# A change to a kernel

A Trainium2 kernel in raw Bass. Each change is traced through the code before it is run; then its result is given, and at the end why.

## The inputs

From the reference program:

~~~python
D_MODEL = 1024
BATCH = 1
SEQ = 256
DEPTH = 4
DEC_BATCH = 8
DEC_SEQ = 8
PAST_LEN = 2048
PAGE_SIZE = 128
N_MIXERS = 4
EPS = 1e-6
CHUNK = 128
D_A = D_MODEL
A_GROUPS = 8
A_GDIM = D_A // A_GROUPS
POOL_WINDOWS = (2, 4, 8, 16)
POOL_GROUPS = len(POOL_WINDOWS)
POOL_GDIM = D_MODEL // POOL_GROUPS
POOL_BUF = max(POOL_WINDOWS) - 1
D_C = D_MODEL
CONV_WIDTH = 31
CONV_BUF = CONV_WIDTH - 1
GDN_HEADS = 8
GDN_DK = 128
GDN_DV = 128
GDN_CONV = 4
GDN_BUF = GDN_CONV - 1
GDN_QKV = GDN_HEADS * (2 * GDN_DK + GDN_DV)
GDN_CHUNK = 64
D_FF = 2816
FFN_CONV = 3
FFN_BUF = FFN_CONV - 1
N_A = (DEPTH + 3) // 4
N_B = (DEPTH + 2) // 4
N_C = (DEPTH + 1) // 4
N_D = DEPTH // 4
kernel_name = 'hybrid_chunkmlp_pool_conformer_gdn_step'
F32 = jnp.float32
~~~

The reference program's inputs, by name, type and shape:

~~~text
x_prompt: float32 [1, 256, 1024]
x_sample: float32 [8, 8, 1024]
state_pool: float32 [1, 8, 15, 1024]
state_conv: float32 [1, 8, 30, 1024]
state_gdn_conv: float32 [1, 8, 3, 3072]
state_gdn_S: float32 [1, 8, 8, 128, 128]
state_ffn_conv: float32 [4, 8, 2, 2816]
norm_mix_g: float32 [4, 1024]
norm_ffn_g: float32 [4, 1024]
norm_final_g: float32 [1024]
a_w_in: float32 [1, 1024, 2048]
a_b_in: float32 [1, 2048]
a_ln_g: float32 [1, 1024]
a_ln_b: float32 [1, 1024]
a_w_s: float32 [1, 8, 128, 128]
a_b_s: float32 [1, 8, 128]
a_w_out: float32 [1, 1024, 1024]
b_w_grp: float32 [1, 4, 256, 256]
b_scale: float32 [1, 1024]
c_w_pw1: float32 [1, 1024, 2048]
c_b_pw1: float32 [1, 2048]
c_w_dw: float32 [1, 31, 1024]
c_b_dw: float32 [1, 1024]
c_ln_g: float32 [1, 1024]
c_ln_b: float32 [1, 1024]
c_w_pw2: float32 [1, 1024, 1024]
c_b_pw2: float32 [1, 1024]
d_w_qkv: float32 [1, 1024, 3072]
d_w_conv: float32 [1, 4, 3072]
d_w_ab: float32 [1, 1024, 16]
d_dt_bias: float32 [1, 8]
d_a_log: float32 [1, 8]
d_w_g: float32 [1, 1024, 1024]
d_o_norm_g: float32 [1, 128]
d_w_out: float32 [1, 1024, 1024]
f_w_up: float32 [4, 1024, 5632]
f_w_dw: float32 [4, 3, 2816]
f_b_dw: float32 [4, 2816]
f_w_down: float32 [4, 2816, 1024]
~~~

## The kernel

This version passes the check below. Parts that the changes do not touch are left out, as marked.

~~~python
from contextlib import ExitStack
import concourse.bass as bass
from concourse import mybir
F32 = mybir.dt.float32
F32R = mybir.dt.float32r
ACT = mybir.ActivationFunctionType
ALU = mybir.AluOpType
P = 128
D = 1024
KT = D // P
SEQ, NB, DEC = 256, 8, 8
NT = SEQ + NB * DEC
DEPTH = 4
DFF = 2816
FT = DFF // P
# ... lines 16 to 18 left out
ARENA = 10984
CONVW = 31
PETAPS = 14
POOLW = (2, 4, 8, 16)
CHUNK = 64
CHUNKS = SEQ // CHUNK
TW = 3 * P
# ... lines 26 to 29 left out
FW, PW, CW, QW = padded(2), padded(15), padded(30), padded(3)
def _columns():
    at, out = 0, {}
# ... lines 33 to 38 left out
COL, NCOL = _columns()
# ... lines 40 to 47 left out
START, _u = {}, 0
for _n, _l, _c, _w in PHASES:
    START[_n, _l] = _u
    _u += _c
UNITS = _u
def cols_of(u):
    for n, l, c, w in PHASES:
        if START[n, l] <= u < START[n, l] + c:
            return w or down_cols(u - START[n, l])
    return 0
# ... lines 58 to 63 stand in the diff
    return h + SEQ
class Steps:
    def __init__(self, eng, sem):
        self.eng, self.sem, self.n, self.off = eng, sem, 0, 0
    def mark(self, ins):
        ins.then_inc(self.sem, 1)
        self.n += 1
    def wait(self, but=0):
        self.eng.wait_ge(self.sem, self.off + (self.n - but))
    def enter(self, b, first, per):
        self.at, self.per = self.n, per
        self.off = b * per
        self.n -= first * per
    def leave(self, first, count):
        self.n += first * self.per
        assert self.n - self.at == self.per, (self.n - self.at, self.per)
        self.n += (count - 1) * self.per
        self.off = 0
def trunk_kernel(nc, t, out, layers=DEPTH):
    ctx = ExitStack()
    with ctx:
        def sb(name, shape, dt=F32):
            return ctx.enter_context(nc.sbuf_tensor(name, shape, dt))
        def sem(name):
            return ctx.enter_context(nc.semaphore(name))
        bank = [ctx.enter_context(nc.psum_tensor(f"bank{i}", [P, 512], F32)) for i in range(8)]
        acc = bank[:4]
        stat = bank[4]
        mixb = bank[5:8]
        raw = [sb(f"raw{i}", [P, UNIT]) for i in range(SLOTS)]
        whi = [sb(f"whi{i}", [P, UNIT], F32R) for i in range(SLOTS)]
# ... lines 95 to 100 stand in the diff
        Hh_spare = nc.alloc_sbuf_tensor_at("Hh_spare", [P, spare], F32, offset=nc.sbuf_base - 4 * spare)
        Hl = sb("Hl", [P, FT * NT], F32R)
        Hl_spare = nc.alloc_sbuf_tensor_at("Hl_spare", [P, spare], F32, offset=nc.sbuf_base - 4 * spare)
        par = sb("par", [P, NCOL])
        R = sb("R", [P, NT])
        sd = sb("sd", [P, NT])
        ssq = sb("ssq", [P, NT])
        sq = [sb(f"sq{i}", [P, TW]) for i in range(2)]
        hbuf = [sb(f"hbuf{i}", [P, NT]) for i in range(2)]
        tmp = [sb(f"tmp{i}", [P, NT]) for i in range(2)]
        tmb = [sb(f"tmb{i}", [P, NT]) for i in range(2)]
# ... lines 112 to 116 left out
        ones = sb("ones", [P, P])
        ident = sb("ident", [P, P])
        eps = sb("eps", [P, 1])
        M = sb("M", [P, ARENA])
        raw_full = [sem(f"raw_full{i}") for i in range(SLOTS)]
        hi_ready, lo_ready, unit_done = sem("hi_ready"), sem("lo_ready"), sem("unit_done")
        half_ready = sem("half_ready")
        evac = sem("psum_evacuated")
        g_hi, g_ready = sem("g_hi"), sem("g_ready")
        sq_ready, ssq_ready = sem("sq_ready"), sem("ssq_ready")
        stat_done, std_ready = sem("stat_done"), sem("std_ready")
        h_mid, h_hi, h_ready = sem("h_mid"), sem("h_hi"), sem("h_ready")
# ... lines 129 to 131 left out
        consts = sem("consts")
        dve_steps = sem("dve_steps")
        ln_sum, ln_stat, ln_std = sem("ln_sum"), sem("ln_stat"), sem("ln_std")
        gelu_done = sem("gelu_done")
        v_ready, vT_done, vtok_ready, mixed = sem("v_ready"), sem("vT_done"), sem("vtok_ready"), sem("mixed")
# ... lines 137 to 142 stand in the diff
        conv_taps, tanh_ready, silu_ready = sem("conv_taps"), sem("tanh_ready"), sem("silu_ready")
        l2sq_ready, l2sums = sem("l2sq_ready"), sem("l2sums")
        qk_ready, qk_hist, qk_tail = sem("qk_ready"), sem("qk_history"), sem("qk_tail")
# ... lines 146 to 156 left out
        y_ready, y_stored, fout, stored = sem("y_ready"), sem("y_stored"), sem("fout"), sem("stored")
        def col(name, i=0):
            at = COL[name] + i if isinstance(i, int) else i + COL[name]
            return par[:, at:at + 1] if isinstance(at, int) else par[:, bass.ds(at, 1)]
        def tile_of(buf, m, width=NT):
            return buf[:, m * width:(m + 1) * width] if isinstance(m, int) else buf[:, bass.ds(m * width, width)]
        def prompt(ap):
            return ap[:, 0:SEQ]
        def sample(ap, b=NB):
            return ap[:, SEQ:NT].rearrange("p (b t) -> p b t", b=b)
        def in_pad(ap, h, first, n):
            at = padded_at(h)
            return ap[:, at:at + NB * (h + DEC)].rearrange("p (b t) -> p b t", b=NB)[:, :, first:first + n]
        def tails(ap, h):
            return ap[:, SEQ - DEC:SEQ - DEC + (NB + 1) * (h + DEC)].rearrange("p (b t) -> p b t", b=NB + 1)[:, :, DEC:DEC + h]
        V3, U3 = M[:, 0:KT * NT], M[:, KT * NT:2 * KT * NT]
        at = 2 * KT * NT
        wsT = M[:, at:at + 1024]
# ... lines 175 to 184 stand in the diff
        diag = [M[:, 7296 + i * PETAPS * P:7296 + (i + 1) * PETAPS * P] for i in range(2)]
        room = [[M, 0, ARENA], [Hh_spare, 0, spare], [Hl_spare, 0, spare]]
# ... lines 187 to 205 left out
        VN = two(CHUNKS * P)
# ... lines 207 to 218 left out
        ftq = [stat[:, 0:QW], mixb[1][:, 0:QW]]
# ... lines 220 to 222 left out
        zeroed = [a[:, NT:TW] for a in (kh + vf)] + VN + VNs + [G1, RW, sq[0][:, NT:TW], sq[1][:, NT:TW]] \
            + [f[:, 0:3] for f in fpad]
# ... lines 225 to 231 stand in the diff
            return ap.rearrange("p (n t) -> p n t", n=3)
        def bcast(ap, n, w):
            return ap.rearrange("p (n t) -> p n t", n=1).to_broadcast([P, n, w])
        def sampled(ap, n=DEC):
            return ap.rearrange("p (b t) -> p b t", b=NB)
# ... lines 237 to 240 left out
        NORMS = 2 * layers
# ... lines 242 to 244 left out
        def _(sp):
            sp.dma_start(par[:, :], t["par"]).then_inc(par_in, 16)
            sp.dma_start(X[:, :], t["x"]).then_inc(x_in, 16)
# ... lines 248 to 302 left out
            for name, l, n, w in phases:
# ... lines 304 to 340 left out
                if name == "f_up" and l == 2:
# ... lines 342 to 345 left out
                    for m in range(KT):
                        z = tile_of(zpad, m, CW)
                        sp.dma_start(out["conv_p"][m], z[:, SEQ:SEQ + 30]).then_inc(stored, 16)
                        sp.dma_start(out["conv_s"][m], in_pad(z, 30, DEC, 30)).then_inc(stored, 16)
# ... lines 350 to 355 left out
                if name == "f_up":
                    if l == 0:
                        sp.wait_ge(unit_done, START["f_up", 0] + 1)
                        sp.dma_start(out["chunk_v"], V3.rearrange("p (m t) -> p m t", t=NT)[:, :, 128:NT])\
                            .then_inc(stored, 16)
                        if layers > 1:
# ... lines 362 to 368 stand in the diff
                            for m in range(KT):
                                sp.dma_start(in_pad(tile_of(zpad, m, CW), 30, 0, 30), t["c_st"][m])\
                                    .then_inc(conv_in, 16)
                if name == "f_down":
                    sp.wait_ge(tail_ready, (l + 1) * FT)
                    sp.dma_start(out["ffn"][l], fnew[:, 0:FT * 18]).then_inc(fout, 16)
            for m in range(KT):
                sp.wait_ge(y_ready, m + 1)
                sp.dma_start(out["y"][:, m * NT:(m + 1) * NT], tile_of(X, m)).then_inc(y_stored, 16)
            sp.wait_ge(y_stored, 16 * KT)
            sp.wait_ge(fout, 16 * layers)
            sp.wait_ge(stored, 16 * (1, 2, 18, GDN_STORED)[layers - 1])
        @block.gpsimd
        def _(pool):
            pool.memset(ones[:, :], 1.0).then_inc(consts, 1)
            pool.memset(eps[:, :], EPS).then_inc(consts, 1)
            pool.memset(ident[:, :], 0.0).then_inc(consts, 1)
            pool.wait_ge(consts, 3)
            pool.affine_select(out=ident[:, :], in_=ident[:, :], compare_op=ALU.not_equal, fill=1.0,
                               base=0, pattern=[[-1, P]], channel_multiplier=1).then_inc(consts, 1)
            for i in range(2):
                pool.memset(fpad[i][:, :], 0.0).then_inc(consts, 1)
            def split_lo(u, k, w):
                pool.wait_ge(hi_ready, u + 1)
                if not isinstance(u, int) or u >= SLOTS:
                    pool.wait_ge(unit_done, u - (SLOTS - 1))
                half = w // P // 2 * P
                pool.tensor_tensor(wlo[k][:, 0:half], raw[k][:, 0:half], whi[k][:, 0:half].bitcast(F32),
                                   ALU.subtract).then_inc(half_ready, 1)
                pool.tensor_tensor(wlo[k][:, half:w], raw[k][:, half:w], whi[k][:, half:w].bitcast(F32),
                                   ALU.subtract).then_inc(lo_ready, 1)
# ... lines 400 to 411 left out
            def gdn_pair(b):
# ... lines 413 to 427 left out
                for x in range(2):
                    h = b * 2 + x
                    pool.wait_ge(sv_done, h + 1)
                    last = sampled(eg[x][:, SEQ:NT])[:, :, DEC - 1:DEC].to_broadcast([P, NB, P])
                    pool.tensor_tensor(sampled(SS[x]), sampled(SS[x]), last, ALU.mult).then_inc(sdec_ready, 1)
                for x in range(2):
                    h = b * 2 + x
                    pool.wait_ge(vns_ready, h + 1)
# ... lines 436 to 441 stand in the diff
                    for k in range(4):
                        split_lo(k, k, w)
                    first = 1
                    pool.wait_ge(mix_in, 48)
                    for ap, width in ((wsT, 128), (wbd, 64)):
                        v = ap.rearrange("p (g i) -> p g i", i=width)
                        pool.affine_select(out=v, in_=v, compare_op=ALU.is_ge, fill=0.0, base=0,
                                           pattern=[[0, KT], [1, width]], channel_multiplier=-1)\
                            .then_inc(consts, 1)
                if name == "d_out":
                    first = 1
                if name == "d_vg":
# ... lines 454 to 458 left out
                    continue
                if name == "c_pw1":
                    pool.wait_ge(par_in, 16)
                    conv_body(0)
# ... lines 463 to 468 stand in the diff
                if name == "d_ab":
                    pool.wait_ge(stored, 16 * 18)
# ... lines 471 to 482 stand in the diff
            def unit(u, k, hh, hl, dst, tiles, start=True, stop=True, ready=None):
                pe.wait_ge(hi_ready, u + 1)
                pe.wait_ge(half_ready, u + 1)
                for n, kt in enumerate(tiles):
                    if n == len(tiles) // 2:
                        pe.wait_ge(lo_ready, u + 1)
                    if ready:
                        pe.wait_ge(ready[0], ready[1] + kt + 1)
                    h, lo = tile_of(hh, kt), tile_of(hl, kt)
                    wh, wl = whi[k][:, n * P:(n + 1) * P], wlo[k][:, n * P:(n + 1) * P]
                    nc.tensor.matmul(dst, wh, h, start=start and n == 0, stop=False)
                    nc.tensor.matmul(dst, wh, lo, start=False, stop=False)
                    ins = nc.tensor.matmul(dst, wl, h, start=False, stop=stop and n == len(tiles) - 1)
                ins.then_inc(unit_done, 1)
            def in_unit(u, k, ready=None):
                if not isinstance(u, int) or u > 2:
                    pe.wait_ge(evac, u - 2)
                unit(u, k, Gh, Gl, acc[k][:, 0:NT], range(KT), ready=ready)
            def norm_stat(e):
                pe.wait_ge(ssq_ready, KT * (e + 1))
                if e == 0:
                    pe.wait_ge(consts, 1)
                nc.tensor.matmul(stat[:, 0:NT], ones[:, :], ssq[:, :], start=True, stop=True).then_inc(stat_done, 1)
            def ln_stat_sum(n):
                pe.wait_ge(ln_sum, n)
# ... lines 508 to 514 stand in the diff
            def more_bodies(name, l, first, end):
                u0 = START[name, l]
                with pe.Fori(first, end) as b:
                    for k in range(4):
                        in_unit(b * 4 + (u0 + k), k)
            def out_phase(name, l, tiles_of):
                u0, h0 = START[name, l], htile(l, False)
                for m in range(KT):
                    pe.wait_ge(evac, u0 + m - 2)
                    unit(u0 + m, m % 4, Hh, Hl, acc[m % 4][:, 0:NT], tiles_of(m), ready=(h_ready, h0))
            def down_phase(l):
                u0, h0 = START["f_down", l], htile(l, True)
                def out_tile(u, i, free, ready=None):
                    pe.wait_ge(evac, free)
                    for q, (a, z) in enumerate(PARTS):
# ... lines 530 to 539 stand in the diff
                down_phase(l)
            first_body("a_in", 0, 0)
            for k in range(4):
                in_unit(4 + k, k)
            in_unit(8, 0)
            in_unit(9, 1)
# ... lines 546 to 551 left out
            pe.wait_ge(consts, 8)
            def v_transposes(g):
# ... lines 554 to 556 left out
                v, dst = tile_of(V3, g), mixb[g % 2]
                nc.tensor.transpose(dst[:, 0:128], v[:, 0:128], ident[:, :])
                nc.tensor.transpose(dst[:, 128:256], v[:, 128:256], ident[:, :])
                nc.tensor.transpose(dst[0:64, 256:384], v[:, 256:320], ident[:, :]).then_inc(vT_done, 1)
            def position_mix(g):
# ... lines 562 to 564 left out
                vt, w, dst = vtok[g % 2], wsT[:, g * 128:(g + 1) * 128], mixb[2]
# ... lines 566 to 571 left out
                if g + 1 < KT:
                    v_transposes(g + 1)
                position_mix(g)
# ... lines 575 to 582 stand in the diff
                def conv_taps_of(m, i):
                    pe.wait_ge(z_ready, m + 1)
                    pe.wait_ge(diag_ready, m + 1)
                    if not isinstance(m, int) or m >= 2:
                        pe.wait_ge(conv_read, m - 1)
                    z, at = tile_of(zpad, m, CW), padded_at(30)
                    zs = z[:, at:at + NB * 38].rearrange("p (b t) -> p b t", b=NB)
                    for part in range(2):
                        for n in range(PETAPS):
                            k = DVETAPS + n
                            src = zs[:, :, k:k + DEC] if part else z[:, k:k + SEQ]
                            dst = sample(mixb[i]) if part else prompt(mixb[i])
# ... lines 595 to 601 stand in the diff
                in_unit(u0 + 3, 3)
                conv_taps_of(0, 0)
                with pe.Fori(1, 4) as b:
# ... lines 605 to 611 left out
                out_phase("c_pw2", 2, lambda m: range(KT))
                ffn(2)
            if layers > 3:
# ... lines 615 to 621 stand in the diff
                    pe.wait_ge(l2sq_ready, n + 1)
                    for c in range(3):
                        at = n + 16 * c
                        dst = mixb[0][:, at:at + 1] if isinstance(at, int) else mixb[0][:, bass.ds(at, 1)]
                        ins = nc.tensor.matmul(dst, sq[i][:, c * P:(c + 1) * P], ones[:, 0:1], start=True, stop=True)
                    ins.then_inc(l2sums, 1)
                def turn(dst, src, n=3, w=P):
                    for c in range(n):
                        ins = nc.tensor.transpose(dst[0:w, c * P:(c + 1) * P], src[:, c * w:(c + 1) * w], ident[:, :])
                    return ins
                u0 = START["d_qk", 3]
                for k in range(4):
                    in_unit(u0 + k, k)
                    if k == 0:
                        pe.wait_ge(ab_v, G_READY)
                        turn(mixb[1], G1).then_inc(ab_t, 1)
# ... lines 638 to 778 left out
        def _(act):
            def split_hi(u, full, k, w):
# ... lines 781 to 783 left out
                nc.scalar.activation(whi[k][:, 0:w], raw[k][:, 0:w], ACT.Copy).then_inc(hi_ready, 1)
            def ahead(u0, b, k, w, body=4):
                s = (k + 2) % 4
                if isinstance(b, int):
                    u = u0 + body * b + k + 2
                    if u < LAST:
                        split_hi(u, 16 * (u // 4 + 1), s, cols_of(u))
                else:
                    split_hi(b * body + (u0 + k + 2), b * (4 * body) + 16 * ((u0 + k + 2) // 4 + 1), s,
                             w or down_cols(k + 2))
# ... lines 794 to 796 left out
            def hidden_hi(t_, kt, i):
                act.wait_ge(h_mid, t_ + 1)
                separate(kt)
                nc.scalar.activation(tile_of(Hh, kt), hbuf[i][:, :], ACT.Copy).then_inc(h_hi, 1)
            def residual(e, m, i, x_ready, value):
                act.wait_ge(x_ready, value)
# ... lines 803 to 809 stand in the diff
            def std(done, value, ready):
                act.wait_ge(done, value)
                nc.scalar.activation(sd[:, :], stat[:, 0:NT], ACT.Sqrt, scale=1.0 / D,
                                     bias=eps[:, 0:1]).then_inc(ready, 1)
            def history(j, i):
                nc.scalar.activation(in_pad(fpad[i], 2, 0, 2), tile_of(fst, j, 16).rearrange("p (b t) -> p b t", b=NB),
                                     ACT.Copy).then_inc(hist_ready, 1)
            def gate_hi(t_, kt, i):
                act.wait_ge(h_mid, t_ + 1)
                separate(kt)
                nc.scalar.activation(tile_of(Hh, kt), mixb[i][:, 0:NT], ACT.Copy).then_inc(h_hi, 1)
            def up_body(l, b, first=False, last=False):
                u0, h0 = START["f_up", l], htile(l, True)
                for i in range(2):
# ... lines 824 to 832 left out
                    nc.scalar.activation(mixb[i][:, 0:FW - 2], mixb[i][:, 0:FW - 2], ACT.Silu,
                                         bias=col("f", j * 4 + (l * FT * 4 + 3))).then_inc(sil_ready, 1)
                    new = tile_of(fnew, j, 18).rearrange("p (b t) -> p b t", b=NB + 1)
                    nc.scalar.activation(new, tails(fpad[i], 2), ACT.Copy).then_inc(tail_ready, 1)
                    if not last:
                        history(j + 2, i)
            def down_body(l, b):
                u0 = START["f_down", l]
                for i in range(2):
# ... lines 842 to 847 stand in the diff
                history(1, 1)
                up_body(l, 0, True)
                with act.Fori(1, 10) as b:
                    up_body(l, b)
# ... lines 852 to 857 stand in the diff
            def out_phase(name, l, split=0):
                u0 = START[name, l]
                for m in range(KT):
                    if m >= split:
                        ahead(u0, 0, m, 0)
                    residual(2 * l + 1, m, m % 2, evac, u0 + m + 1)
            act.wait_ge(par_in, 16)
            act.wait_ge(consts, 2)
# ... lines 866 to 869 left out
            for n in range(16):
# ... lines 871 to 873 left out
                act.wait_ge(evac, n + 1)
                nc.scalar.activation(tile_of(V3 if n < 8 else U3, n % 8), tmp[n % 2][:, :],
                                     ACT.Gelu_apprx_tanh, bias=col("a_b", (8 + n) % 16)).then_inc(gelu_done, 1)
            std(ln_stat, 2, ln_std)
            for g in range(KT):
# ... lines 879 to 882 left out
                nc.scalar.activation(vtok[g % 2][0:64, 256:384], mixb[g % 2][0:64, 256:384], ACT.Copy)\
                    .then_inc(vtok_ready, 1)
                if g >= 1:
                    hidden_hi(g - 1, g - 1, (g - 1) % 2)
            hidden_hi(7, 7, 1)
# ... lines 888 to 897 stand in the diff
                def glu_body(b, first=False):
                    for i in range(2):
                        m = b * 2 + i
                        ahead(u0, b, 2 * i, UNIT)
                        if first and i == 0:
                            std(stat_done, 5, std_ready)
                        ahead(u0, b, 2 * i + 1, UNIT)
                        act.wait_ge(evac, b * 4 + (u0 + 2 * i + 2))
                        separate(m)
                        nc.scalar.activation(tmb[i][:, :], tmb[i][:, :], ACT.Sigmoid,
                                             bias=col("c_b1", m * 2 + 1)).then_inc(sig_ready, 1)
# ... lines 909 to 913 left out
                for m in range(KT):
                    h0 = htile(2, False)
# ... lines 916 to 922 left out
            if layers > 3:
# ... lines 924 to 992 left out
                def gdn_pair(b):
# ... lines 994 to 1017 left out
                    for x in range(2):
                        act.wait_ge(osum_done, b * 2 + (x + 1))
                        nc.scalar.activation(sq[x][:, 0:NT], bank[4 * x + 2][:, 0:NT], ACT.Sqrt, scale=1.0 / P,
                                             bias=eps[:, 0:1]).then_inc(osd_ready, 1)
# ... lines 1022 to 1027 left out
                act.wait_ge(stored, 16 * GDN_STORED)
# ... lines 1029 to 1031 left out
        def _(dve):
            S = Steps(dve, dve_steps)
            vec = nc.vector
            def hidden_lo(t_, kt, i):
                dve.wait_ge(h_hi, t_ + 1)
# ... lines 1037 to 1043 stand in the diff
                                             op1=ALU.subtract).then_inc(g_ready, 1)
                dve.wait_ge(sq_ready, m + (e * KT + 1))
                if first:
                    vec.tensor_copy(ssq[:, :], sq[i][:, 0:NT]).then_inc(ssq_ready, 1)
                else:
                    dve.wait_ge(ssq_ready, m + e * KT)
                    vec.tensor_tensor(ssq[:, :], ssq[:, :], sq[i][:, 0:NT], ALU.add).then_inc(ssq_ready, 1)
            def factor(ready, value):
                dve.wait_ge(ready, value)
                S.mark(vec.reciprocal(R[:, :], sd[:, :]))
                S.wait()
            def gate_lo(t_, kt, i):
                dve.wait_ge(h_hi, t_ + 1)
                vec.tensor_tensor(tile_of(Hl, kt), mixb[i][:, 0:NT], tile_of(Hh, kt).bitcast(F32),
                                  ALU.subtract).then_inc(h_ready, 1)
# ... lines 1059 to 1083 left out
                u0, h0 = START["f_up", l], htile(l, True)
# ... lines 1085 to 1097 left out
            def down_body(l, b, first=False):
                u0 = START["f_down", l]
                for i in range(2):
                    m = b * 2 + i
                    dve.wait_ge(unit_done, b * 8 + (u0 + 4 * i + 4))
                    vec.tensor_tensor(tile_of(X, m), acc[i][:, 0:NT], tile_of(X, m), ALU.add).then_inc(evac, 4)
                    residual(2 * l + 2, m, i, first and i == 0)
# ... lines 1105 to 1117 left out
            def out_phase(name, l, add):
                u0 = START[name, l]
                for m in range(KT):
                    dve.wait_ge(unit_done, u0 + m + 1)
                    add(m, acc[m % 4][:, 0:NT], tile_of(X, m)).then_inc(evac, 1)
                    residual(2 * l + 1, m, m % 2, m == 0)
# ... lines 1124 to 1167 left out
            for g in range(KT):
# ... lines 1169 to 1175 left out
                if g >= 1:
                    S.wait()
# ... lines 1178 to 1180 left out
                vec.tensor_tensor(sample(tmp[g % 2]), sample(mixb[2]),
                                  bs[:, 0:DEC].rearrange("p (n t) -> p n t", n=1).to_broadcast([P, NB, DEC]),
                                  ALU.add).then_inc(mix_read, 1)
                dve.wait_ge(mix_read, g + 1)
                if g >= 2:
                    dve.wait_ge(h_ready, g - 1)
                vec.tensor_tensor(hbuf[g % 2][:, :], tmp[g % 2][:, :], tile_of(U3, g), ALU.mult).then_inc(h_mid, 1)
                hidden_lo(g, g, g % 2)
# ... lines 1189 to 1238 stand in the diff
                        u = b * 4 + (u0 + 2 * i)
                        dve.wait_ge(unit_done, u + 1)
                        if not first:
                            dve.wait_ge(z_ready, m - 1)
                        vec.tensor_tensor(tmp[i][:, :], acc[2 * i][:, 0:NT], R[:, :], ALU.mult).then_inc(evac, 1)
                        dve.wait_ge(unit_done, u + 2)
                        vec.tensor_tensor(tmb[i][:, :], acc[2 * i + 1][:, 0:NT], R[:, :], ALU.mult).then_inc(evac, 1)
# ... lines 1246 to 1250 left out
                        vec.scalar_tensor_tensor(out=zs[:, :, 30:38], in0=sample(tmp[i]), scalar=col("c_b1", m * 2),
                                                 in1=sample(tmb[i]), op0=ALU.add, op1=ALU.mult).then_inc(z_ready, 1)
                        dve.wait_ge(z_ready, m + 1)
                        S.wait()
# ... lines 1255 to 1520 left out
                vec.scalar_tensor_tensor(out=x, in0=x, scalar=col("gain", 8 * KT + m), in1=R[:, :],
                                         op0=ALU.mult, op1=ALU.mult).then_inc(y_ready, 1)
# ... lines 1523 to 1541 left out
    inv = np.zeros((4, 16), np.float32)
    for g, w in enumerate(POOLW):
        inv[g] = 1.0 / np.minimum(np.arange(16) + 1, w)
# ... lines 1545 to 1560 left out
    par = np.zeros((P, NCOL), np.float32)
# ... lines 1562 to 1642 left out
~~~

## The check

Each version is built for the chip and then run in the instruction-level simulator with its race detector on. The run must end, and the outputs must be finite and agree with the reference within bounds. A version can fail by a data race, a semaphore race, a deadlock, NaN or inf, wrong values, a read of memory that it has not written, or a refusal by the build. The simulator fills memory that was never written with NaN and refuses most reads of bytes that still belong to an earlier tile. The race detector takes semaphore waits and drains, with what follows from them, as order. Queue order serves between TensorE's matmuls and transposes, except in the row-tile case below; on another engine it does not order a compute instruction's write after an earlier compute instruction's read, whatever the distance. It also counts as data races, when nothing orders them, two engines on one PSUM bank and 32-partition quadrant, reads included; two matmuls from different row tiles of one tiling mode into one bank and quadrant; and two Pool instructions in which different Q7 cores both read or both write the same 16 partitions, the cores being counted from each operand's start partition. A wait on an engine's compute instruction covers its earlier compute instructions. Most reads of SBUF or PSUM bytes last written under another tensor's name are refused, padding included.

## Change 1, to the kernel above

~~~diff
--- before.py
+++ after.py
@@ -58,6 +58,8 @@
 def down_cols(k):
     a, b = PARTS[k % 4]
     return (b - a) * P
+def gains(e):
+    return KT * (e - (e > 2))
 def htile(layer, ffn):
     return layer * (KT + FT) + (KT if ffn else 0)
 def padded_at(h):
@@ -95,6 +97,7 @@
         wlo = [sb(f"wlo{i}", [P, UNIT], F32R) for i in range(SLOTS)]
         X = sb("X", [P, KT * NT])
         Gh = sb("Gh", [P, KT * NT], F32R)
+        Gf = nc.alloc_sbuf_tensor_at("Gf", [P, KT * NT], F32, offset=nc.sbuf_base - 4 * KT * NT)
         Gl = sb("Gl", [P, KT * NT], F32R)
         Hh = sb("Hh", [P, FT * NT], F32R)
         spare = (FT - KT) * NT
@@ -137,6 +140,10 @@
         mix_read = sem("mix_read")
         sig_ready, z_ready, ca_done = sem("sig_ready"), sem("z_ready"), sem("ca_done")
         conv_in, pool_in = sem("conv_in"), sem("pool_in")
+        band_steps, band_ready, band_scaled = sem("band_steps"), sem("band_ready"), sem("band_scaled")
+        x_turned, xT_ready, p_turned, pT_ready = sem("x_turned"), sem("xT_ready"), sem("p_turned"), sem("pT_ready")
+        colsum_done, colstd_ready = sem("colsum_done"), sem("colstd_ready")
+        r_ready, pool_state = sem("r_ready"), sem("pool_state")
         diag_ready, conv_done, conv_read = sem("diag_ready"), sem("conv_done"), sem("conv_read")
         gdn_in, rows_stored, rows_in = sem("gdn_in"), sem("rows_stored"), [sem("rows_in0"), sem("rows_in1")]
         states_in = [sem("states_in0"), sem("states_in1")]
@@ -175,10 +182,20 @@
         wbd = M[0:64, at + 1024:at + 1536]
         bsb = M[:, at + 1536:at + 2560]
         vtok = [M[:, at + 2560 + 384 * i:at + 2560 + 384 * (i + 1)] for i in range(2)]
-        hp = [M[:, PW * i:PW * (i + 1)] for i in range(2)]
-        lv = [M[:, PW * (2 + i):PW * (3 + i)] for i in range(2)]
-        pst = M[:, 4 * PW:4 * PW + KT * NB * 15]
-        pnew = M[:, 4 * PW + KT * NB * 15:4 * PW + KT * (2 * NB + 1) * 15]
+        pst = M[:, 0:KT * NB * 15]
+        pnew = M[:, KT * NB * 15:KT * (2 * NB + 1) * 15]
+        at = KT * (2 * NB + 1) * 15
+        xT = [M[:, at + TW * m:at + TW * (m + 1)] for m in range(KT)]
+        at += KT * TW
+        pstT = M[0:NB * 15, at:at + KT * P]
+        at += KT * P
+        BW = 2 * P + 16 + 2 * NB * DEC
+        band = [M[:, at + BW * g:at + BW * (g + 1)] for g in range(4)]
+        at += 4 * BW
+        bandr = [M[:, at + BW * g:at + BW * (g + 1)] for g in range(4)]
+        at += 4 * BW
+        rcol = M[:, at:at + 4]
+        BAND0, BAND1, BANDN, BANDO = 0, P + 16, 2 * P + 16, 2 * P + 16 + NB * DEC
         Z3 = M[:, 0:KT * NT]
         zpad = M[:, KT * NT:KT * NT + KT * CW]
         DVETAPS = CONVW - PETAPS
@@ -225,7 +242,7 @@
         scr_g = nc.dram_tensor("scr_g", [HEADS, 2, NT], F32).ap()
         scr_n = nc.dram_tensor("scr_n", [2 * HEADS, NT], F32).ap()
         GDN_STORED = 18 + 1 + 2 * HEADS
-        ZEROS = 11 + len(zeroed)
+        ZEROS = 9 + len(zeroed)
         BETA, GC, KDEC, EG = 0, 32, 64, 96
         C_BETA, C_GC, C_KDEC, C_EG, C_BEG = (HEADS * i for i in range(5))
         def tile3(ap):
@@ -362,7 +379,7 @@
                             sp.wait_ge(stored, 16)
                             sp.dma_start(pst, t["b_st"]).then_inc(pool_in, 16)
                     if l == 1:
-                        sp.wait_ge(unit_done, START["f_up", 1] + 1)
+                        sp.wait_ge(pool_state, 3)
                         sp.dma_start(out["pool"], pnew).then_inc(stored, 16)
                         if layers > 2:
                             sp.wait_ge(stored, 32)
@@ -436,6 +453,57 @@
                     pool.tensor_tensor(sampled(VX[x]), bcast(VNs[x], NB, P),
                                        mseq.rearrange("p (b t) -> p b t", t=1).to_broadcast([P, NB, P]),
                                        ALU.mult).then_inc(vx_ready, 1)
+            def pooling_bands(g):
+                w, B = POOLW[g], band[g]
+                x, y = B[:, BAND0:BAND1], B[:, BAND1:BANDN]
+                n, o = B[0:64, BANDN:BANDO], B[0:120, BANDO:BW]
+                G.mark(pool.memset(B[:, 16:BW], 1.0 / w))
+                G.mark(pool.tensor_copy(B[:, 0:16], par[:, COL["inv"] + 16 * g:COL["inv"] + 16 * g + 16]))
+                G.wait()
+                G.mark(pool.affine_select(out=x, in_=x, compare_op=ALU.is_ge, fill=0.0, base=0,
+                                          pattern=[[1, P + 16]], channel_multiplier=-1))
+                G.mark(pool.affine_select(out=y, in_=y, compare_op=ALU.is_ge, fill=0.0, base=0,
+                                          pattern=[[1, P]], channel_multiplier=-1))
+                n3, o3 = sampled(n), sampled(o)
+                G.mark(pool.affine_select(out=n3, in_=n3, compare_op=ALU.is_ge, fill=0.0, base=0,
+                                          pattern=[[DEC, NB], [1, DEC]], channel_multiplier=-1))
+                G.mark(pool.affine_select(out=o3, in_=o3, compare_op=ALU.is_ge, fill=0.0, base=w - 16,
+                                          pattern=[[-15, NB], [-1, DEC]], channel_multiplier=1))
+                G.wait()
+                G.mark(pool.affine_select(out=x, in_=x, compare_op=ALU.is_ge, fill=0.0, base=w - 1,
+                                          pattern=[[-1, P + 16]], channel_multiplier=1))
+                G.mark(pool.affine_select(out=y, in_=y, compare_op=ALU.is_ge, fill=0.0, base=w - 1,
+                                          pattern=[[-1, P]], channel_multiplier=1))
+                G.mark(pool.affine_select(out=n3, in_=n3, compare_op=ALU.is_ge, fill=0.0, base=0,
+                                          pattern=[[-DEC, NB], [0, DEC]], channel_multiplier=1))
+                pool.affine_select(out=o3, in_=o3, compare_op=ALU.is_ge, fill=0.0, base=14,
+                                   pattern=[[15, NB], [0, DEC]], channel_multiplier=-1).then_inc(band_ready, 1)
+                G.wait()
+                G.mark(pool.affine_select(out=n3, in_=n3, compare_op=ALU.is_ge, fill=0.0, base=w - 1,
+                                          pattern=[[-DEC, NB], [-1, DEC]], channel_multiplier=1))
+                pool.tensor_tensor(x[:, 0:P], x[:, 0:P], ident[:, :], ALU.subtract).then_inc(band_ready, 1)
+                pool.tensor_tensor(y, y, ident[:, :], ALU.subtract).then_inc(band_ready, 1)
+                G.wait()
+                pool.tensor_tensor(n, n, ident[0:64, 0:64], ALU.subtract).then_inc(band_ready, 1)
+            def pool_states():
+                pool.wait_ge(r_ready, 1)
+                pool.wait_ge(pool_in, 16)
+                pool.wait_ge(g_hi, KT * 3)
+                x = Gf[:, :].rearrange("p (m t) -> p m t", t=NT)
+                new = pnew.rearrange("p (m t) -> p m t", t=135)
+                old = pst.rearrange("p (m b t) -> p m b t", b=NB, t=15)
+                pool.tensor_tensor(new[:, :, 0:15], x[:, :, SEQ - 15:SEQ], R[:, SEQ - 15:SEQ]
+                                   .rearrange("p (m t) -> p m t", m=1).to_broadcast([P, KT, 15]),
+                                   ALU.mult).then_inc(pool_state, 1)
+                for b in range(NB):
+                    ins = pool.tensor_tensor(new[:, :, 22 + 15 * b:30 + 15 * b], x[:, :, SEQ + DEC * b:SEQ + DEC * (b + 1)],
+                                             R[:, SEQ + DEC * b:SEQ + DEC * (b + 1)]
+                                             .rearrange("p (m t) -> p m t", m=1).to_broadcast([P, KT, DEC]), ALU.mult)
+                ins.then_inc(pool_state, 1)
+                for b in range(NB):
+                    ins = pool.tensor_copy(new[:, :, 15 + 15 * b:22 + 15 * b], old[:, :, b, 8:15])
+                ins.then_inc(pool_state, 1)
+            G = Steps(pool, band_steps)
             for name, l, n, w in phases:
                 u0, first = START[name, l], 0
                 if name == "a_in":
@@ -463,6 +531,20 @@
                     with pool.Fori(1, 4) as b:
                         conv_body(b)
                     continue
+                if name == "f_down" and l == 0:
+                    pool.wait_ge(stored, 16)
+                    for b in range(n // 4):
+                        for k in range(4):
+                            split_lo(b * 4 + u0 + k, k, down_cols(k))
+                        if b in (1, 3, 5, 6):
+                            pooling_bands((1, 3, 5, 6).index(b))
+                    continue
+                if name == "b_grp":
+                    for k in range(4):
+                        if k == 2:
+                            pool_states()
+                        split_lo(u0 + k, k, w)
+                    first = 1
                 with pool.Fori(first, n // 4) as b:
                     for k in range(4):
                         split_lo(b * 4 + (u0 + k), k, w or down_cols(k))
@@ -471,12 +553,9 @@
                     pool.wait_ge(std_ready, 7)
                     for ap in zeroed:
                         pool.memset(ap, 0.0).then_inc(consts, 1)
-                if name == "f_up" and l in (0, 1) and l + 1 < layers:
-                    pool.wait_ge(stored, 16 * (l + 1))
-                    if l == 0:
-                        for i in range(2):
-                            pool.memset(hp[i][:, 0:15], 0.0).then_inc(consts, 1)
-                    else:
+                if name == "f_up" and l == 1 and l + 1 < layers:
+                    pool.wait_ge(stored, 32)
+                    if True:
                         pool.memset(zpad.rearrange("p (m c) -> p m c", c=CW)[:, :, 0:30], 0.0).then_inc(consts, 1)
         @block.tensor
         def _(pe):
@@ -508,7 +587,7 @@
                 nc.tensor.matmul(stat[:, 0:NT], ones[:, :], ssq[:, :], start=True, stop=True).then_inc(ln_stat, 1)
             def first_body(name, l, e):
                 u0 = START[name, l]
-                in_unit(u0, 0, (g_ready, KT * e))
+                in_unit(u0, 0, (g_ready, gains(e)))
                 norm_stat(e)
                 for k in range(1, 4):
                     in_unit(u0 + k, k)
@@ -530,10 +609,51 @@
                         unit(u + q, q, Hh, Hl, acc[i][:, 0:NT], range(a, z), q == 0, q == 3, ready)
                 out_tile(u0, 0, u0 - 3, (h_ready, h0))
                 out_tile(u0 + 4, 1, u0)
+                if l == 0:
+                    for m in range(2, KT):
+                        out_tile(u0 + 4 * m, m % 2, u0 + 4 * (m - 1))
+                        if m == KT - 1:
+                            turn_pool_state()
+                        turn_x(m - 2)
+                    turn_x(KT - 2)
+                    turn_x(KT - 1)
+                    return
                 with pe.Fori(1, 4) as b:
                     for i in range(2):
                         u = b * 8 + (u0 + 4 * i)
                         out_tile(u, i, u - 4)
+            def turn_x(m):
+                pe.wait_ge(g_hi, 2 * KT + m + 1)
+                if m >= 2:
+                    pe.wait_ge(xT_ready, m - 1)
+                x, dst = tile_of(Gf, m), mixb[m % 2]
+                nc.tensor.transpose(dst[:, 0:128], x[:, 0:128], ident[:, :])
+                nc.tensor.transpose(dst[:, 128:256], x[:, 128:256], ident[:, :])
+                nc.tensor.transpose(dst[0:64, 256:384], x[:, 256:320], ident[:, :]).then_inc(x_turned, 1)
+            def turn_pool_state():
+                pe.wait_ge(pool_in, 16)
+                for m in range(KT):
+                    ins = nc.tensor.transpose(acc[2 + m // 4][0:120, m % 4 * P:(m % 4 + 1) * P], tile_of(pst, m, 120), ident[:, :])
+                ins.then_inc(p_turned, 1)
+            def column_sums():
+                pe.wait_ge(ssq_ready, KT * 3)
+                nc.tensor.matmul(mixb[2][:, 0:1], ssq[:, 0:128], ones[:, 0:1], start=True, stop=True)
+                nc.tensor.matmul(mixb[2][:, 1:2], ssq[:, 128:256], ones[:, 0:1], start=True, stop=True)
+                nc.tensor.matmul(mixb[2][0:64, 2:3], ssq[:, 256:320], ones[:, 0:1], start=True, stop=True).then_inc(colsum_done, 1)
+            def pool_tile(m):
+                g, dst = m // 2, mixb[m % 2]
+                B, C, px = bandr[g], band[g], pstT[:, m * P:(m + 1) * P]
+                pe.wait_ge(xT_ready, KT)
+                pe.wait_ge(pT_ready, 2)
+                pe.wait_ge(band_scaled, 3 * (g + 1))
+                if m >= 2:
+                    pe.wait_ge(h_ready, htile(1, False) + m - 1)
+                nc.tensor.matmul(dst[:, 128:256], xT[m][:, 128:256], B[:, BAND1:BANDN], start=True, stop=False)
+                nc.tensor.matmul(dst[:, 128:144], xT[m][:, 0:128], B[:, 128:144], start=False, stop=True)
+                nc.tensor.matmul(dst[:, 0:128], xT[m][:, 0:128], B[:, 0:128], start=True, stop=True)
+                nc.tensor.matmul(dst[:, 256:320], px, C[0:120, BANDO:BW], start=True, stop=False)
+                nc.tensor.matmul(dst[:, 256:320], xT[m][0:64, 256:384], B[0:64, BANDN:BANDO], start=False, stop=True)\
+                    .then_inc(h_mid, 1)
             def ffn(l):
                 first_body("f_up", l, 2 * l + 1)
                 more_bodies("f_up", l, 1, 11)
@@ -575,8 +695,17 @@
             out_phase("a_out", 0, lambda m: range(KT))
             ffn(0)
             if layers > 1:
+                column_sums()
                 norm_stat(2)
-                out_phase("b_grp", 1, lambda m: (m // 2 * 2, m // 2 * 2 + 1))
+                u0 = START["b_grp", 1]
+                pool_tile(0)
+                pool_tile(1)
+                for m in range(KT):
+                    if m + 2 < KT:
+                        pool_tile(m + 2)
+                    pe.wait_ge(evac, u0 + m - 2)
+                    unit(u0 + m, m % 4, Hh, Hl, acc[m % 4][:, 0:NT], (m // 2 * 2, m // 2 * 2 + 1),
+                         ready=(h_ready, htile(1, False)))
                 ffn(1)
             if layers > 2:
                 u0 = START["c_pw1", 2]
@@ -595,7 +724,7 @@
                             ins = nc.tensor.matmul(dst, diag[i][:, n * P:(n + 1) * P], src,
                                                    start=n == 0, stop=n == PETAPS - 1)
                     ins.then_inc(conv_done, 1)
-                in_unit(u0, 0, (g_ready, KT * 4))
+                in_unit(u0, 0, (g_ready, gains(4)))
                 norm_stat(4)
                 in_unit(u0 + 1, 1)
                 in_unit(u0 + 2, 2)
@@ -615,7 +744,7 @@
                 u0 = START["d_ab", 3]
                 pe.wait_ge(evac, u0)
                 for q in range(4):
-                    unit(u0 + q, q, Gh, Gl, acc[0][:, 0:NT], range(2 * q, 2 * q + 2), q == 0, q == 3, (g_ready, 48))
+                    unit(u0 + q, q, Gh, Gl, acc[0][:, 0:NT], range(2 * q, 2 * q + 2), q == 0, q == 3, (g_ready, gains(6)))
                 norm_stat(6)
                 pe.wait_ge(consts, ZEROS)
                 def l2_sum(n, i):
@@ -803,7 +932,10 @@
                 if not isinstance(m, int) or e * KT + m >= 2:
                     act.wait_ge(ssq_ready, m + (e * KT - 1))
                 separate(m)
-                if e < NORMS:
+                if e == 2:
+                    nc.scalar.activation(tile_of(Gf, m), tile_of(X, m), ACT.Copy,
+                                         scale=col("gain", m + e * KT)).then_inc(g_hi, 1)
+                elif e < NORMS:
                     nc.scalar.activation(tile_of(Gh, m), tile_of(X, m), ACT.Copy,
                                          scale=col("gain", m + e * KT)).then_inc(g_hi, 1)
                 nc.scalar.activation(sq[i][:, 0:NT], tile_of(X, m), ACT.Square).then_inc(sq_ready, 1)
@@ -842,6 +974,17 @@
                     for q in range(4):
                         ahead(u0, b, 4 * i + q, 0, 8)
                     residual(2 * l + 2, b * 2 + i, i, evac, b * 8 + (u0 + 4 * i + 4))
+                    if l == 0 and 2 * b + i >= 2:
+                        if 2 * b + i == KT - 1:
+                            act.wait_ge(p_turned, 1)
+                            for c in range(2):
+                                nc.scalar.activation(pstT[:, 512 * c:512 * (c + 1)], acc[2 + c][0:120, :],
+                                                     ACT.Copy).then_inc(pT_ready, 1)
+                        x_columns(2 * b + i - 2)
+            def x_columns(m):
+                act.wait_ge(x_turned, m + 1)
+                nc.scalar.activation(xT[m][:, 0:256], mixb[m % 2][:, 0:256], ACT.Copy)
+                nc.scalar.activation(xT[m][0:64, 256:384], mixb[m % 2][0:64, 256:384], ACT.Copy).then_inc(xT_ready, 1)
             def ffn(l):
                 act.wait_ge(fst_in, 16 * (l + 1))
                 history(0, 0)
@@ -852,6 +995,12 @@
                 up_body(l, 10, last=True)
                 gate_hi(htile(l, True) + FT - 1, FT - 1, 1)
                 down_body(l, 0)
+                if l == 0:
+                    for b in range(1, 4):
+                        down_body(l, b)
+                    x_columns(KT - 2)
+                    x_columns(KT - 1)
+                    return
                 with act.Fori(1, 3) as b:
                     down_body(l, b)
                 down_body(l, 3)
@@ -888,10 +1037,23 @@
             out_phase("a_out", 0)
             ffn(0)
             if layers > 1:
+                act.wait_ge(colsum_done, 1)
+                nc.scalar.activation(rcol[:, 0:2], mixb[2][:, 0:2], ACT.Sqrt, scale=1.0 / D, bias=eps[:, 0:1])
+                nc.scalar.activation(rcol[0:64, 2:3], mixb[2][0:64, 2:3], ACT.Sqrt, scale=1.0 / D, bias=eps[0:64, 0:1])\
+                    .then_inc(colstd_ready, 1)
                 std(stat_done, 3, std_ready)
+                u0 = START["b_grp", 1]
+                def pooled_hi(m):
+                    act.wait_ge(h_mid, htile(1, False) + m + 1)
+                    nc.scalar.activation(tile_of(Hh, m), mixb[m % 2][:, 0:NT], ACT.Copy).then_inc(h_hi, 1)
+                pooled_hi(0)
+                pooled_hi(1)
+                act.wait_ge(pool_state, 2)
                 for m in range(KT):
-                    hidden_hi(htile(1, False) + m, m, m % 2)
-                out_phase("b_grp", 1)
+                    if m + 2 < KT:
+                        pooled_hi(m + 2)
+                    ahead(u0, 0, m, 0)
+                    residual(3, m, m % 2, evac, u0 + m + 1)
                 ffn(1)
             if layers > 2:
                 u0 = START["c_pw1", 2]
@@ -1037,7 +1199,7 @@
                 vec.tensor_tensor(tile_of(Hl, kt), hbuf[i][:, :], tile_of(Hh, kt).bitcast(F32),
                                   ALU.subtract).then_inc(h_ready, 1)
             def residual(e, m, i, first):
-                if e < NORMS:
+                if e < NORMS and e != 2:
                     dve.wait_ge(g_hi, m + (e * KT + 1))
                     vec.scalar_tensor_tensor(out=tile_of(Gl, m), in0=tile_of(X, m), scalar=col("gain", m + e * KT),
                                              in1=tile_of(Gh, m).bitcast(F32), op0=ALU.mult,
@@ -1189,50 +1351,40 @@
             out_phase("a_out", 0, plain_add)
             ffn(0)
             if layers > 1:
-                factor(std_ready, 3)
-                dve.wait_ge(pool_in, 16)
-                dve.wait_ge(consts, 10)
-                h0, at = htile(1, False), padded_at(15)
+                dve.wait_ge(colstd_ready, 1)
+                S.mark(vec.reciprocal(rcol[:, 0:2], rcol[:, 0:2]))
+                S.mark(vec.reciprocal(rcol[0:64, 2:3], rcol[0:64, 2:3]))
+                dve.wait_ge(band_ready, 16)
+                S.wait()
+                for g in range(4):
+                    B, C = band[g], bandr[g]
+                    vec.tensor_scalar(C[:, BAND0:BAND1], B[:, BAND0:BAND1], rcol[:, 0:1], None, ALU.mult).then_inc(band_scaled, 1)
+                    vec.tensor_scalar(C[:, BAND1:BANDN], B[:, BAND1:BANDN], rcol[:, 1:2], None, ALU.mult).then_inc(band_scaled, 1)
+                    vec.tensor_scalar(C[0:64, BANDN:BANDO], B[0:64, BANDN:BANDO], rcol[0:64, 2:3], None, ALU.mult)\
+                        .then_inc(band_scaled, 1)
+                dve.wait_ge(std_ready, 3)
+                vec.reciprocal(R[:, :], sd[:, :]).then_inc(r_ready, 1)
+                h0, u0 = htile(1, False), START["b_grp", 1]
+                def pooled_lo(m):
+                    dve.wait_ge(h_hi, h0 + m + 1)
+                    vec.tensor_tensor(tile_of(Hl, m), mixb[m % 2][:, 0:NT], tile_of(Hh, m).bitcast(F32),
+                                      ALU.subtract).then_inc(h_ready, 1)
+                pooled_lo(0)
+                pooled_lo(1)
                 for m in range(KT):
-                    i, w = m % 2, POOLW[m // 2]
-                    h_, x, g = hp[i], tile_of(X, m), col("gain", 2 * KT + m)
-                    S.wait()
-                    S.mark(vec.tensor_copy(in_pad(h_, 15, 0, 15), tile_of(pst, m, 120).rearrange("p (b t) -> p b t", b=NB)))
-                    S.mark(vec.scalar_tensor_tensor(out=h_[:, 15:at], in0=prompt(x), scalar=g, in1=prompt(R),
-                                                    op0=ALU.mult, op1=ALU.mult))
-                    S.mark(vec.scalar_tensor_tensor(out=in_pad(h_, 15, 15, DEC), in0=sample(x), scalar=g, in1=sample(R),
-                                                    op0=ALU.mult, op1=ALU.mult))
-                    S.wait()
-                    new = tile_of(pnew, m, 135)
-                    S.mark(vec.tensor_copy(new[:, 0:15], h_[:, SEQ:SEQ + 15]))
-                    S.mark(vec.tensor_copy(new[:, 15:135].rearrange("p (b t) -> p b t", b=NB), in_pad(h_, 15, DEC, 15)))
-                    src, size, n = h_, 2, 0
-                    while size <= w:
-                        dst = lv[n % 2]
-                        S.mark(vec.tensor_tensor(dst[:, size - 1:PW], src[:, size - 1:PW],
-                                                 src[:, size - 1 - size // 2:PW - size // 2], ALU.add))
-                        S.wait()
-                        src, size, n = dst, size * 2, n + 1
-                    hb = hbuf[i]
-                    dve.wait_ge(h_ready, h0 + m - 1)
-                    S.mark(vec.tensor_tensor(tmb[0][:, 0:16], src[:, 15:31], par[:, COL["inv"] + 16 * (m // 2):COL["inv"] + 16 * (m // 2) + 16], ALU.mult))
-                    S.mark(vec.scalar_tensor_tensor(out=hb[:, 16:SEQ], in0=src[:, 31:at], scalar=1.0 / w, in1=h_[:, 31:at],
-                                                    op0=ALU.mult, op1=ALU.subtract))
-                    S.mark(vec.scalar_tensor_tensor(out=sample(hb), in0=in_pad(src, 15, 15, DEC), scalar=1.0 / w,
-                                                    in1=in_pad(h_, 15, 15, DEC), op0=ALU.mult, op1=ALU.subtract))
-                    S.wait()
-                    vec.tensor_tensor(hb[:, 0:16], tmb[0][:, 0:16], h_[:, 15:31], ALU.subtract).then_inc(h_mid, 1)
-                    if m >= 1:
-                        hidden_lo(h0 + m - 1, m - 1, 1 - i)
-                hidden_lo(h0 + 7, 7, 1)
-                out_phase("b_grp", 1, lambda m, ps, x: vec.scalar_tensor_tensor(
-                    out=x, in0=ps, scalar=col("b_scale", m), in1=x, op0=ALU.mult, op1=ALU.add))
+                    if m + 2 < KT:
+                        pooled_lo(m + 2)
+                    x = tile_of(X, m)
+                    dve.wait_ge(unit_done, u0 + m + 1)
+                    vec.scalar_tensor_tensor(out=x, in0=acc[m % 4][:, 0:NT], scalar=col("b_scale", m), in1=x,
+                                             op0=ALU.mult, op1=ALU.add).then_inc(evac, 1)
+                    residual(3, m, m % 2, m == 0)
                 ffn(1)
             if layers > 2:
                 factor(std_ready, 5)
                 u0, at = START["c_pw1", 2], padded_at(30)
                 dve.wait_ge(conv_in, 16 * KT)
-                dve.wait_ge(consts, 11)
+                dve.wait_ge(consts, 9)
                 def glu_body(b, first=False):
                     for i in range(2):
                         m = b * 2 + i
~~~

### Trace

1. The diff in order.
- `gains(e)`: new count for `g_ready`, which skips norm 2.
- `Gf`: an F32 name placed over `Gh`'s bytes (4·8·320 = 10240 B).
- Ten new semaphores.
- Arena `M`: `hp`/`lv` go; `pst`/`pnew` move to column 0; `xT`, `pstT`, `band`, `bandr`, `rcol` are new.
- `ZEROS` goes from 11 to 9 plus the list.
- SP: the pool store waits on `pool_state` 3.
- Pool: `pooling_bands`, `pool_states`, an unrolled f_down 0, a peeled b_grp; two `hp` memsets go.
- PE: `turn_x`, `turn_pool_state`, `column_sums`, `pool_tile` on `mixb` and `acc[2:4]`; a new b_grp loop.
- ACT: `Gf` at e=2, `x_columns`, `pstT`, `rcol`, `pooled_hi`.
- DVE: no `Gl` at e=2; `rcol` reciprocals, band scaling, `pooled_lo`.

2. `gains`. `g_ready` grows by 8 for e=0, 1, 3, 4, 5, 6, 7. Before e=3 it is 16, and gains(3)=8·2=16. gains(4)=24 and gains(6)=40. gains(1)=8. `g_hi` still grows at e=2, so DVE's `m + (e*KT + 1)` at e=3 holds. Agrees.

3. Arena sizes. pst is 0..960 and pnew 960..2040. xT is 8·384, to 5112. pstT runs to 6136. BW = 256+16+128 = 400, so band reaches 7736, bandr 9336 and rcol 9340, below 10984. Offsets are BAND1=144, BANDN=272, BANDO=336.

4. Does `xT[0]` (2040..2424) overwrite V3 (0..2560) under the `chunk_v` DMA? ACT writes it after `x_turned` 1. PE runs `turn_x(0)` after `out_tile` m=2, whose units wait on `lo_ready`. Pool gives those after `pool.wait_ge(stored, 16)` at f_down 0. Ordered. `band` (from 6136) lies over wsT, wbd, bsb and vtok, whose readers finished in layer 0 before a_out, and Pool's `unit_done` waits cover that.

5. Pool band steps. memset 16:400 and copy 0:16 precede a `G.wait()`; each later select on one region follows a `G.wait()` covering the former. The last o3 select carries `band_ready`, and nothing on Pool touches o3 afterwards. Count per g: 1+2+1 = 4, so 16 in all, as DVE waits. Every operand starts at partition 0, so each Q7 core keeps its own 16 partitions. The read of `par` has no direct wait, but the `unit_done` values already awaited follow from ACT's `par_in` wait. `ident` is likewise behind PE's `consts` 8.

6. Band values. x keeps j≥p and j≤p+w-1, with 1/min(t+1,w) in the first 16 columns. Columns 128:144 carry prompt tokens into the second half. n keeps 8b≤p≤8b+t and p≥8b+t-w+1. o keeps s≥t+16-w and s≤14, with p=15b+s; since w≤16 the bound s≥0 follows. `ident` is subtracted on x[0:128], y and n only. Scaling rows by 1/rms of the source token turns gained X into normalised h; o stays unscaled because the history is already normalised. Matches the old average minus h.

7. `Gf` over `Gh`. ACT writes `Gf` at e=2, after f_up's units have finished reading `Gh` (evac of f_down implies them). PE transposes `Gf`, and Pool reads `Gf`: both under the written name. Can e=3 write `Gh` too early? ACT has waited `x_turned` 8 and `act.wait_ge(pool_state, 2)`, which follows Pool's `Gf` reads. PE then reads `Gh` only after `g_ready` of each new tile. Closed.

8. f_down 0 on PE and ACT. PE at m=2 runs units u0+8..11, then `turn_x(0)`, needing `g_hi` 17 from ACT tile 0. ACT tile 2 splits ahead past u0+11, does its residual, then waits `x_turned` 1. At m=7 PE runs `turn_pool_state`, then `turn_x(5)`, 6 and 7. ACT waits `p_turned`, copies two halves, then takes columns 5, 6, 7. `turn_x(7)` needs `xT_ready` 6, given after column 5. No cycle. ACT's bodies are b=0, 1, 2, 3, so all eight tiles occur once.

9. PSUM sharing there. `mixb[0:2]` was last read by the gate code, covered by the `h_ready` waits in f_down. `acc[2]`/`acc[3]` are idle in f_down; their earlier contents are evacuated because `out_tile` waits on evac past f_up. b_grp units 2 and 3 reuse them after `pe.wait_ge(pT_ready, 2)`. Each bank takes four 128-column transposes, 512 columns exactly, rows 0:120, and ACT reads rows 0:120.

10. `column_sums` writes `mixb[2]` columns 0, 1 and rows 0:64 of column 2; ACT reads just those. DVE's reciprocals are marked and waited before the scaling. `ssq` is next overwritten after `std_ready` 3, hence after both PE reads.

11. `pool_tile` accumulation. Columns 128:256 start, and 128:144 accumulates before `dst[:, 0:128]` uses start. The Trainium skill's PSUM page says a `first_mm` clears the bank's bits and not data, so finished sums remain; nothing accumulates into 128:256 afterwards. 256:320 starts with `px`, then adds the sample part at once. K is 120 then 64, both from row 0, so no second row tile position. All operands are initialised: xT rows 0:64 for columns 256:384, pstT rows 0:120.

12. The b_grp rendezvous. `h_mid` starts at htile(1)=30; tile m gives 31+m, all now from PE; the earlier DVE increments were consumed through `h_ready`, and DVE's later ones follow `h_hi`. Reuse of `mixb[m % 2]` at m=2 waits `h_ready` 31, after both ACT and DVE read tile 0. PE at m=0 issues tile 2 then unit 0; DVE takes lo(2) then evacuates unit 0. PE unit 2 needs tile 3, which DVE gives in m=1. Middle m=4 needs tile 5, given in DVE's m=3 after unit 2. Last m=7 needs 6 and 7, given by m=5. No cycle.

13. Pool in b_grp. Units 0 and 1 were split high ahead in f_down. `pool_states` needs `r_ready`, which needs only `norm_stat(2)` and the bands. ACT waits `pool_state` 2 before splitting unit 2, and Pool needs unit 2 only afterwards. Closed. Columns in `pnew`: 0:15, then 15+15b..22+15b from the old history and 22+15b..30+15b new. R is rewritten after `std_ready` 4, behind ACT's `pool_state` wait.

14. Counts. `consts`: 6 at the start, 2 for the mixes, 1 for zpad = 9, as DVE waits and as `ZEROS` has.

15. SP drops `unit_done` for `pool_state` 3 before the conv-state DMAs into zpad (2560..7280), which lies over xT, pstT and band. Can they pass `pool_tile(7)`? `pool_state` 3 alone does not order that. Pool's zpad memset comes after f_up's splits, which wait on far later `unit_done`. For SP the order rests on how many f_up loads precede this block; those load lines are left out. If all 44 precede it, raw slot reuse implies units well past b_grp. The printed lines do not show a failure.

16. Weighing: no certain fault appears. The riskiest new access is ACT's e=3 write over `Gf`, closed by `act.wait_ge(pool_state, 2)`. The residual doubt is step 15, a possible data race. The forecast is a pass.

Verdict before the run: it passes the check (chance of passing: 72 in 100).

### Result

The version passed the check. It also gave the right result on a Trainium2 chip.

## Why change 1 passed

A near version deadlocked:

~~~text
DeadlockException: Deadlock detected!
simulate(): machine quiescent with 7 timeline(s) still parked — deadlock:
  Core 0: ACT waits for DVE, DVE waits for ACT.
  The program has branches, so an instruction said to be still to come may never run.
  Core 0: ACT is stuck at I-9144 (Activation, kernel.py:952): h_mid (Sem115) is 31 and must be >= 39. DVE I-11546 (TensorTensor, kernel.py:1244) would add 1, but comes 6 instructions after I-11527, where DVE is stuck; 22 more instructions would add to it.
[cut]
~~~

From that version to this one:

~~~diff
--- before.py
+++ after.py
@@ -143,5 +143,5 @@
         band_steps, band_ready, band_scaled = sem("band_steps"), sem("band_ready"), sem("band_scaled")
         x_turned, xT_ready, p_turned, pT_ready = sem("x_turned"), sem("xT_ready"), sem("p_turned"), sem("pT_ready")
-        colsum_done, colstd_ready, pooled = sem("colsum_done"), sem("colstd_ready"), sem("pooled")
+        colsum_done, colstd_ready = sem("colsum_done"), sem("colstd_ready")
         r_ready, pool_state = sem("r_ready"), sem("pool_state")
         diag_ready, conv_done, conv_read = sem("diag_ready"), sem("conv_done"), sem("conv_read")
@@ -654,5 +654,5 @@
                 nc.tensor.matmul(dst[:, 256:320], px, C[0:120, BANDO:BW], start=True, stop=False)
                 nc.tensor.matmul(dst[:, 256:320], xT[m][0:64, 256:384], B[0:64, BANDN:BANDO], start=False, stop=True)\
-                    .then_inc(pooled, 1)
+                    .then_inc(h_mid, 1)
             def ffn(l):
                 first_body("f_up", l, 2 * l + 1)
@@ -1045,5 +1045,5 @@
                 u0 = START["b_grp", 1]
                 def pooled_hi(m):
-                    act.wait_ge(pooled, m + 1)
+                    act.wait_ge(h_mid, htile(1, False) + m + 1)
                     nc.scalar.activation(tile_of(Hh, m), mixb[m % 2][:, 0:NT], ACT.Copy).then_inc(h_hi, 1)
                 pooled_hi(0)
~~~

The rule comes from the code: `h_mid` is one running count, read at absolute values. `htile(1, False)` is 30 and `htile(1, True)` is 38, so the eight pooling tiles of layer 1 must contribute eight increments. The old DVE loop gave them with `.then_inc(h_mid, 1)`. This version removes that loop, and `pool_tile` now ends its last matmul with `.then_inc(h_mid, 1)`, which lifts the count from 30 to 38 over its eight calls. ACT's `pooled_hi` reads it as `htile(1, False) + m + 1`, 31 to 38. The first `gate_hi` of f_up 1 then asks for 39, which DVE's first gate increment supplies.

The near version signalled a private semaphore, `pooled`, so `h_mid` stayed at 30 through b_grp. In f_up 1, DVE's first increment made it 31. The message shows exactly that: ACT I-9144 finds 31 and needs 39, eight short. DVE's next increment, I-11546, lies behind I-11527, where DVE waits for ACT. That wait is likely on ACT's copy of the same gate; the message does not name its semaphore.

The other easy break, ACT's norm 3 write of `Gh` over `Gf`, is held by `act.wait_ge(pool_state, 2)` after PE's transposes and Pool's reads.

The trace in hindsight. The forecast was right. Step 12 decided it: `h_mid` starts at 30 and PE supplies 31 to 38. It stopped there, without following the total to the first gate of f_up 1, which needs 39; that is where the near version hung. Step 13 is false in "needs only `norm_stat(2)` and the bands": DVE also waits `dve.wait_ge(colstd_ready, 1)` before the reciprocal that gives `r_ready`, so `column_sums` and ACT's `rcol` square roots are needed too. The chain still has no cycle. Step 1 miscounts the semaphores: the diff adds eleven, not ten, which changes nothing in the verdict. Step 15 rested on left-out load lines; the clean run settles its doubt about a zpad race in the checker.

To carry over. When a change moves the producer of a value to another engine, and its semaphore is waited on at absolute counts elsewhere, check that the new producer keeps the same number of increments up to the next phase's first wait.
